# A change to a kernel

A Trainium2 kernel in Tile. Each change is traced through the code before it is run; then its result is given, and at the end why.

## The inputs

From the reference program:

~~~python
D_MODEL = 1024
BATCH = 1
SEQ = 128
DEPTH = 1
DEC_BATCH = 1
DEC_SEQ = 512
PAST_LEN = 128
GRID_W = 64
D_HYENA = 1024
N_HEADS = 16
HEAD_DIM = 64
D_ATTN = N_HEADS * HEAD_DIM
WIN_ROWS_MAX = 8
WIN_COLS = 16
FILTER_EMB = 33
FILTER_BANDS = (FILTER_EMB - 1) // 2
FILTER_HIDDEN = 64
DECAY_TARGET = 1e-2
FAST_DECAY_PCT = 0.3
SLOW_DECAY_PCT = 1.5
MIN_DECAY = math.log(DECAY_TARGET) / SLOW_DECAY_PCT
MAX_DECAY = math.log(DECAY_TARGET) / FAST_DECAY_PCT
DECAY_SHIFT = 0.05
LN_EPS = 1e-5
ALPHA = (2.0 * DEPTH) ** 0.25
BETA = (8.0 * DEPTH) ** -0.25
D_IN = 4 * D_HYENA + 4 * D_ATTN + 2 * D_MODEL
NEG_INF = -1e30
kernel_name = "hyena_natten_gated_deepnorm_step"
_drawn_inputs = setup_inputs
def setup_inputs(seed: int = 0) -> dict:
    key = jax.random.key(seed)
    ks = jax.random.split(key, 24)
    def nrm(k, shape, s):
        return jax.random.normal(k, shape, jnp.float32) * s
    return {
        "x_prompt": nrm(ks[0], (BATCH, SEQ, D_MODEL), 1.0),
        "x_sample": nrm(ks[1], (DEC_BATCH, DEC_SEQ, D_MODEL), 1.0),
        "c": nrm(ks[2], (DEC_BATCH, D_MODEL), 1.0),
        "cache_k": nrm(ks[3], (DEC_BATCH, DEPTH, PAST_LEN, N_HEADS, HEAD_DIM), 1.0),
        "cache_v": nrm(ks[4], (DEC_BATCH, DEPTH, PAST_LEN, N_HEADS, HEAD_DIM), 1.0),
        "c_ctx": nrm(ks[5], (D_MODEL,), 1.0),
        "w_ada": nrm(ks[6], (DEPTH, D_MODEL, 3 * D_MODEL), 0.5 * D_MODEL ** -0.5),
        "b_ada": nrm(ks[7], (DEPTH, 3 * D_MODEL), 0.02),
        "w_in": nrm(ks[8], (DEPTH, D_MODEL, D_IN), D_MODEL ** -0.5),
        "conv_w": nrm(ks[9], (DEPTH, 3, 3 * D_HYENA), 0.5),
        "conv_b": nrm(ks[10], (DEPTH, 3 * D_HYENA), 0.02),
        "filt_w1": nrm(ks[11], (DEPTH, FILTER_EMB, FILTER_HIDDEN), FILTER_EMB ** -0.5),
        "filt_b1": nrm(ks[12], (DEPTH, FILTER_HIDDEN), 0.1),
        "filt_w2": nrm(ks[13], (DEPTH, FILTER_HIDDEN, FILTER_HIDDEN), FILTER_HIDDEN ** -0.5),
        "filt_b2": nrm(ks[14], (DEPTH, FILTER_HIDDEN), 0.1),
        "filt_w3": nrm(ks[15], (DEPTH, FILTER_HIDDEN, 2 * D_HYENA), 0.1 * FILTER_HIDDEN ** -0.5),
        "filt_freq": 1.0 + nrm(ks[16], (DEPTH, 2, FILTER_HIDDEN), 0.1),
        "hyena_d": nrm(ks[17], (DEPTH, D_HYENA), 0.5),
        "rpb": nrm(ks[18], (DEPTH, N_HEADS, 2 * WIN_ROWS_MAX - 1, 2 * WIN_COLS - 1), 0.1),
        "w_bh": nrm(ks[19], (DEPTH, D_HYENA, D_MODEL), BETA * D_HYENA ** -0.5),
        "w_ba": nrm(ks[20], (DEPTH, D_ATTN, D_MODEL), BETA * D_ATTN ** -0.5),
        "w_out": nrm(ks[21], (DEPTH, D_MODEL, D_MODEL), BETA * D_MODEL ** -0.5),
        "ln_g": 1.0 + nrm(ks[22], (DEPTH, D_MODEL), 0.01),
        "ln_b": nrm(ks[23], (DEPTH, D_MODEL), 0.01),
    }
def setup_inputs(seed=0):
    import zlib
    import numpy as np
    out = dict(_drawn_inputs(seed))
    spreads = {}
    factors = {'c': 2.863,
     'cache_k': 8.0,
     'cache_v': 8.0,
     'conv_w': 3.017,
     'conv_b': 8.0,
     'filt_w1': 4.364,
     'filt_b1': 8.0,
     'filt_w2': 4.569,
     'filt_b2': 8.0,
     'filt_w3': 4.2,
     'filt_freq': 8.0,
     'hyena_d': 4.01,
     'rpb': 8.0,
     'w_bh': 3.058,
     'w_ba': 4.928,
     'w_out': 2.879,
     'ln_g': 5.65,
     'ln_b': 5.817}
    for name, (base, spread) in spreads.items():
        noise = np.random.default_rng([zlib.crc32(name.encode()), seed]).standard_normal(out[name].shape)
        drawn = base * np.exp(spread * noise) if base else spread * noise
        out[name] = __import__('jax').numpy.asarray(drawn.astype(out[name].dtype))
    for name, factor in factors.items():
        out[name] = (out[name] * factor).astype(out[name].dtype)
    return out
~~~

## The kernel

This version passes the check below. Parts that the changes do not touch are left out, as marked.

~~~python
import math
from contextlib import ExitStack
import numpy as np
import concourse.bass as bass
import concourse.tile as tile
from concourse import mybir
from concourse._compat import with_exitstack
F32 = mybir.dt.float32
F32R = mybir.dt.float32r
AF = mybir.ActivationFunctionType
ALU = mybir.AluOpType
PSUM = bass.MemoryType.PSUM
D = 1024
LP = 128
LS = 512
NK = 8
NT = 640
HALF = 320
PC = 0
SC = 128
ALPHA = 2.0 ** 0.25
LN_EPS = 1e-5
BIG = 1e30
T_Q, T_K, T_V, T_GA, T_MH, T_MA, T_BH, T_BA, T_WO = 32, 40, 48, 56, 64, 72, 80, 88, 96
KEYW = (24, 32, 32, 24)
TM_OFF = (0, 320, 704)
TM_LEN = 1024
@with_exitstack
def tile_hyena_natten_step(ctx: ExitStack, tc: tile.TileContext, a, o):
    nc = tc.nc
    P = 128
    def f(ap):
        return ap.bitcast(F32)
    def fr(ap):
        return ap.bitcast(F32R)
    def two(t):
        return t.rearrange("p (a b) -> p a b", a=2)
    pinned = [True]
    last = []
    def load_to(dst, src):
        ins = nc.sync.dma_start(dst, src)
        last[:] = [ins]
        if pinned[0]:
            tc.keep_in_program_order(ins)
    def weave(main, side, n_main, n_side):
        done, taken = 0, 0
        for _ in main:
            done += 1
            while taken * n_main < done * n_side:
                if next(side, StopIteration) is StopIteration:
                    break
                taken += 1
        for _ in side:
            pass
    left, right = ctx.enter_context(ExitStack()), ctx.enter_context(ExitStack())
    const = left.enter_context(tc.tile_pool(name="const", bufs=1))
    wp = left.enter_context(tc.tile_pool(name="wp", bufs=2))
    yhp = left.enter_context(tc.tile_pool(name="yhp", bufs=1))
    hp = right.enter_context(tc.tile_pool(name="hp", bufs=1, side="right"))
    ps_mm = ctx.enter_context(tc.tile_pool(name="ps_mm", bufs=2, space=PSUM))
    ps_ax = ctx.enter_context(tc.tile_pool(name="ps_ax", bufs=4, space=PSUM))
    def aux(name):
        return ps_ax.tile([P, 512], F32, tag="aux", name=name)
    def split(dst_h, dst_l, src, eng=None):
        hi = nc.scalar.activation(dst_h, src, AF.Copy)
        return hi, (eng or nc.vector).tensor_tensor(dst_l, src, f(dst_h), op=ALU.subtract)
    def load(name, shape):
        t = const.tile(shape, F32, tag=name, name=name)
        nc.scalar.dma_start(t[:], a[name])
        return t
    def row(pool, tag, name, dt=F32, bufs=NK + 1):
        return pool.tile([P, NT], dt, tag=tag, bufs=bufs, name=name)
    cc = const.tile([P, NK, 2], F32, tag="cc", name="cc")
    load_to(cc[:], a["cc"])
    hH = hp.tile([P, NK, NT], F32R, tag="hH", name="hH")
    hL = hp.tile([P, NK, NT], F32R, tag="hL", name="hL")
    st = const.tile([P, NK, 32], F32, tag="st", name="st")
    mod = const.tile([P, 2, NK, 2], F32, tag="mod", name="mod")
    early, raws, banks = {}, {}, {}
    def wraw(i):
        raws[i] = wp.tile([P, 1024], F32, tag="raw", name=f"raw{i}")
        load_to(raws[i][:], a["wall"][i])
    def wtile(i, eng=None, dst=None):
        if i in early:
            return early.pop(i)
        if i not in raws:
            wraw(i)
        if dst is None:
            wh = wp.tile([P, 1024], F32R, tag="wh", name=f"wh{i}")
            wl = wp.tile([P, 1024], F32R, tag="wl", name=f"wl{i}")
            dst = [wh[:]], [wl[:]]
        raw, n = raws.pop(i), 1024 // len(dst[0])
        for j, (wh, wl) in enumerate(zip(*dst)):
            split(wh, wl, raw[:, n * j : n * j + n], eng)
        return [[w[c // n][:, c % n : c % n + P] for c in range(0, 1024, P)] for w in dst]
    def mm3(out, lh, ll, rh, rl, start=True, stop=True):
        nc.tensor.matmul(out, lh, rh, start=start, stop=False, skip_group_check=True)
        nc.tensor.matmul(out, lh, rl, start=False, stop=False, skip_group_check=True)
        nc.tensor.matmul(out, ll, rh, start=False, stop=stop, skip_group_check=True)
    def bank(i, ps_pair=None):
        if ps_pair:
            return (*ps_pair, None)
        both = ps_mm.tile([P, 2, 512], F32, tag="mm", name=f"mm{i}")
        return both[:, 0], both[:, 1], both
    def accumulate(ps, w, k, xh, xl):
        for wt, x, first, last in ((w[0], xh, True, False), (w[0], xl, False, False), (w[1], xh, False, True)):
            for hf in range(2):
                nc.tensor.matmul(
                    ps[hf][:, :HALF], wt[k], x[:, hf * HALF : (hf + 1) * HALF],
                    start=(first and k == 0), stop=(last and k == NK - 1), skip_group_check=True,
                )
    def proj(i, xh=None, xl=None, eng=None):
        if i in banks:
            return banks.pop(i)
        w = wtile(i, eng)
        ps = bank(i)
        for k in range(NK):
            accumulate(ps, w, k, xh[k] if xh else hH[:, k], xl[k] if xl else hL[:, k])
        return ps
    out = {"yh": {}}
    hy = ctx.enter_context(ExitStack())
    hyc = hy.enter_context(tc.tile_pool(name="hyc", bufs=1, side="right"))
    hid = hyc.tile([P, 640], F32R, tag="hid", name="hid")
    hw = hy.enter_context(tc.tile_pool(name="hw", bufs=1, side="right"))
    hwa_stack = ctx.enter_context(ExitStack())
    hwa = hwa_stack.enter_context(tc.tile_pool(name="hwa", bufs=1))
    def temp(tag, name, bufs=1):
        return hw.tile([P, NT], F32, tag=tag, bufs=bufs, name=name)
    def hidden_loads():
        for name, shape in (("fs1", [64, 2]), ("fw2", [64, P]), ("fs2", [P, 2]), ("fw1", [33, 64])):
            out[name] = const.tile(shape, F32, tag=name, name=name)
            nc.scalar.dma_start(out[name][:], a[name])
        out["zemb"] = temp("u", "zemb", 4)[:33]
        nc.scalar.dma_start(out["zemb"], a["zemb"])
    C1 = 6.28125
    C2 = 0.0019350051879882812
    C3 = float(np.float32(2 * math.pi - C1 - C2))
    MAGIC = 12582912.0
    def sin_layer(n, fs, w, src, dst):
        ar = temp("e", f"arg{n}")[:n]
        kr = temp("plus", f"turns{n}")[:n]
        for hf in range(2):
            hs = slice(hf * 320, hf * 320 + 320)
            ps = aux(f"ps_f{n}{hf}")
            nc.tensor.matmul(ps[:n, :320], w[:], src[:, hs], start=True, stop=True)
            nc.vector.tensor_scalar(ar[:, hs], ps[:n, :320], fs[:n, 0:1], fs[:n, 1:2], op0=ALU.add, op1=ALU.mult)
        nc.vector.tensor_scalar(kr, ar, 1.0 / (2 * math.pi), MAGIC, op0=ALU.mult, op1=ALU.add)
        nc.vector.tensor_scalar_add(kr, kr, -MAGIC)
        for c in (C1, C2, C3):
            nc.vector.scalar_tensor_tensor(ar, kr, -c, ar, op0=ALU.mult, op1=ALU.add)
        nc.vector.tensor_scalar(ar, ar, 3.1415925, -3.1415925, op0=ALU.min, op1=ALU.max)
        nc.scalar.activation(dst, ar, AF.Sin)
    def hidden1():
        out["hf1"] = temp("u", "hf1", 4)[:64]
        sin_layer(64, out["fs1"], out["fw1"], out["zemb"], out["hf1"])
    def hidden2():
        hf2 = temp("minus", "hf2")[:]
        sin_layer(P, out["fs2"], out["fw2"], out["hf1"], hf2)
        nc.scalar.activation(hid[:], hf2, AF.Copy)
        nc.vector.tensor_tensor(hid[64:], hf2[64:], f(hid[64:]), op=ALU.subtract)
    th0 = const.tile([P, 2 * NK], F32, tag="th0", name="th0")
    ccf = cc[:].rearrange("p k c -> p (k c)")
    nc.scalar.activation(th0[:], ccf, AF.Tanh, scale=0.5)
    nc.vector.scalar_tensor_tensor(th0[:], th0[:], 1.0, ccf, op0=ALU.add, op1=ALU.mult)
    nc.gpsimd.memset(st[:], 0.0)
    nc.vector.tensor_scalar_mul(st[:, :, 0:2], th0[:].rearrange("p (k c) -> p k c", c=2), 0.5)
    def ada(ch, ps, raw):
        load_to(raw, a["wada"][ch])
        for t in range(2):
            for j in range(4):
                kt = 4 * t + j
                nc.tensor.matmul(
                    ps[32 * j : 32 * j + 32, :], st[:, kt, :], raw[:, P * kt : P * kt + P],
                    start=(t == 0), stop=(t == 1), skip_group_check=True, tile_position=(0, 32 * j),
                )
    def prologue():
        backlog = []
        def work(n):
            for i, k in backlog[:n]:
                accumulate(banks[i], early[i], k, hH[:, k], hL[:, k])
            del backlog[:n]
        def begin(i, dst=None, ps_pair=None):
            early[i] = wtile(i, dst=dst)
            banks[i] = bank(i, ps_pair)
        for n in ("bss", "sel"):
            out[n] = load(n, a[n].shape)
        nc.vector.tensor_scalar_add(out["bss"][:, 1], out["bss"][:, 1], 1.0)
        hidden_loads()
        for n in ("convw", "hyd", "ident"):
            out[n] = load(n, a[n].shape)
        WORK = ((0, 0, 0), (0, 1, 0), (1, 1, 1), (1, 2, 2), (1, 1, 1), (1, 1, 1), (1, 1, 1), (1, 1, 1))
        ready = []
        for k in range(NK):
            psa = aux(f"adaT{k}")
            wt = hw.tile([P, 2048], F32, tag="XWFXWFXW"[k], name=f"ada{k}")
            for part in range(2):
                ada(part * 8 + k, psa[:, part * P : part * P + P], wt[:, 1024 * part : 1024 * part + 1024])
                work(WORK[k][part])
            row_ = hwa.tile([P, 2 * P], F32, tag="fb", bufs=2, name=f"row{k}")
            nc.scalar.activation(row_[:], psa[:, : 2 * P], AF.Copy)
            xt = row(yhp, "yh", f"xt{k}")
            load_to(xt[:], a["xT"][:, k])
            if k == 0:
                begin(0)
            if k == 1:
                begin(8)
            if k == 2:
                w1 = [row(yhp, "yh", f"w1_{i}", F32R)[:, :512] for i in range(4)]
                begin(1, (w1[:2], w1[2:]), (aux("mm1lo"), aux("mm1hi")))
            if k == 7:
                w9 = hw.tile([P, 2, 1024], F32R, tag="X", name="w9")
                early[9] = wtile(9, dst=([w9[:, 0]], [w9[:, 1]]))
            work(WORK[k][2])
            psm = aux(f"modT{k}")
            for c in range(2):
                nc.tensor.matmul(
                    psm[:, c * 2 : c * 2 + 2], row_[:, c * P : c * P + P], out["sel"][:, 0:2],
                    start=True, stop=True, skip_group_check=True,
                )
            nc.vector.tensor_tensor(
                mod[:, :, k, :], psm[:, 0:4].rearrange("p (s c) -> p s c", s=2),
                out["bss"][:, :, k : k + 1].to_broadcast([P, 2, 2]), op=ALU.add,
            )
            hx = hwa.tile([P, NT], F32, tag="cv", bufs=2, name=f"hx{k}")
            for c, s0, n in ((0, PC, LP), (1, SC, LS)):
                nc.vector.tensor_scalar(
                    hx[:, s0 : s0 + n], xt[:, s0 : s0 + n], mod[:, 1, k, c : c + 1], mod[:, 0, k, c : c + 1],
                    op0=ALU.mult, op1=ALU.add,
                )
            split(hH[:, k], hL[:, k], hx[:], nc.vector if k % 2 else nc.gpsimd)
            if k == 1:
                hidden1()
            if k == 5:
                hidden2()
            ready.append(k)
            backlog += [(i, j) for i, k0 in ((0, 0), (8, 1), (1, 2)) for j in ready if k >= k0 and (j == k or k == k0)]
        load_filter(0)
        dft_consts()
        work(len(backlog))
    dftH = hyc.tile([P, 2, 5, 2, P], F32R, tag="dftH", name="dftH")
    dftL = hyc.tile([P, 2, 5, 2, P], F32R, tag="dftL", name="dftL")
    ndH = hyc.tile([P, 2, P], F32R, tag="ndH", name="ndH")
    ndL = hyc.tile([P, 2, P], F32R, tag="ndL", name="ndL")
    def dft_consts():
        raw = hw.tile([P, 2560], F32, tag="F", name="draw")
        for i in range(2):
            load_to(raw[:, i * 1280 : i * 1280 + 1280], a["dft"][:, i * 1280 : i * 1280 + 1280])
        for i in range(4):
            cs = slice(i * 640, i * 640 + 640)
            for ins in split(dftH[:].rearrange("p a b c d -> p (a b c d)")[:, cs], dftL[:].rearrange("p a b c d -> p (a b c d)")[:, cs], raw[:, cs], nc.gpsimd):
                tc.keep_in_program_order(ins)
        for nd, src in ((ndH, dftH), (ndL, dftL)):
            nc.scalar.activation(nd[:], f(src[:, 0, 3]), AF.Copy, scale=-1.0)
    def dft_pair(ps, cls, c_src, s_src):
        for i, (sh, sl) in enumerate((c_src, s_src)):
            mm3(ps[i], dftH[:, 0, cls, i, :], dftL[:, 0, cls, i, :], sh, sl)
    pre = {}
    def load_decay(q, cls):
        pre[q, cls] = hwa.tile([P, 256], F32, tag="dec", bufs=2, name=f"dec{q}_{cls}")
        load_to(pre[q, cls][:], a["decay"][:, q, cls])
    def load_filter(q):
        pre[q] = hwa.tile([P, 512], F32, tag="sd", bufs=2, name=f"w3_{q}")
        load_to(pre[q][:], a["fw3"][:, q])
        load_decay(q, 0)
        load_decay(q, 2)
    def filter_spectrum(q):
        if q not in pre:
            load_filter(q)
        w3 = pre[q]
        w3h = hwa.tile([P, 512], F32R, tag="w3h", name=f"w3h_{q}")
        w3l = hwa.tile([P, 512], F32R, tag="w3l", name=f"w3l_{q}")
        split(w3h[:], w3l[:], w3[:])
        def src(cls):
            ps = aux(f"fl{q}_{cls}")
            hs = hid[:, cls * P : cls * P + P]
            nc.tensor.matmul(ps[:], hs, w3h[:], start=True, stop=False)
            nc.tensor.matmul(ps[:], hs, w3l[:], start=False, stop=True)
            if (q, cls) not in pre:
                load_decay(q, cls)
            dec = pre[q, cls]
            fb = hwa.tile([P, 2, 256], F32, tag="fb", bufs=2, name=f"fb{q}_{cls}")
            nc.vector.tensor_tensor(fb[:], two(ps[:]), dec[:].unsqueeze(1).to_broadcast([P, 2, 256]), op=ALU.mult)
            if cls in (0, 4):
                nc.gpsimd.memset(fb[0:1, 1, :], 0.0)
            sd = hwa.tile([P, 2, 256], F32, tag="sd", bufs=2, name=f"sd{q}_{cls}")
            nc.gpsimd.tensor_tensor(sd[:, 0], fb[:, 0], fb[:, 1], op=ALU.add)
            nc.gpsimd.tensor_tensor(sd[:, 1], fb[:, 0], fb[:, 1], op=ALU.subtract)
            sh = hw.tile([P, 2, 256], F32R, tag="shl", bufs=4, name=f"sh{q}_{cls}")
            sl = hw.tile([P, 2, 256], F32R, tag="shl", bufs=4, name=f"sl{q}_{cls}")
            split(sh[:], sl[:], sd[:])
            return (sh[:, 0], sl[:, 0]), (sh[:, 1], sl[:, 1])
        s0 = src(0)
        yield
        x = hw.tile([P, 10, 256], F32, tag="F", name=f"F{q}")
        out[f"F{q}"] = x
        pa = aux(f"fa{q}")
        dft_pair((pa[:, 0:256], pa[:, 256:512]), 0, *s0)
        nc.scalar.activation(x[:, 0:6:5], two(pa[:]), AF.Copy)
        yield
        s2 = src(2)
        yield
        pb = aux(f"fb{q}")
        dft_pair((pb[:, 0:256], pb[:, 256:512]), 2, *s2)
        nc.vector.tensor_tensor(x[:, 1:7:5], x[:, 0:6:5], two(pb[:]), op=ALU.add)
        nc.vector.tensor_tensor(x[:, 3:8:4], x[:, 0:6:5], two(pb[:]), op=ALU.subtract)
        yield
        pc = pd = None
        for cls in (1, 3):
            cs, ds = src(cls)
            yield
            first = cls == 1
            if first:
                pc = aux(f"fc{q}")
                pd = aux(f"fd{q}")
            for dst, i, (sh, sl), neg, lead in (
                (pc[:, :256], 0, cs, False, True), (pc[:, 256:], 1, ds, False, False),
                (pd[:, :256], 1, cs, not first, True), (pd[:, 256:], 0, ds, not first, False),
            ):
                lh, ll = (ndH[:, i], ndL[:, i]) if neg else (dftH[:, 0, cls, i], dftL[:, 0, cls, i])
                mm3(dst, lh, ll, sh, sl, start=first and lead, stop=not first)
            yield
        nc.vector.tensor_tensor(x[:, 0:6:5], x[:, 1:7:5], two(pc[:]), op=ALU.add)
        nc.vector.tensor_tensor(x[:, 1:7:5], x[:, 1:7:5], two(pc[:]), op=ALU.subtract)
        nc.vector.tensor_tensor(x[:, 2:9:6], x[:, 3:8:4], two(pd[:]), op=ALU.add)
        nc.vector.tensor_tensor(x[:, 3:8:4], x[:, 3:8:4], two(pd[:]), op=ALU.subtract)
        yield
        s4 = src(4)
        yield
        pp = aux(f"fp{q}")
        dft_pair((pp[:, 0:256], pp[:, 256:512]), 4, *s4)
        nc.scalar.activation(x[:, 4:10:5], two(pp[:]), AF.Copy)
        yield
    N_FILTER = 11
    zss = []
    for i in range(2):
        zs = hwa.tile([P, 644], F32, tag=f"zs{i}", name=f"zs{i}")
        nc.gpsimd.memset(zs[:, 0:1], 0.0)
        nc.gpsimd.memset(zs[:, 129:130], 0.0)
        nc.gpsimd.memset(zs[:, 642:643], 0.0)
        zss.append(zs)
    def conv_tile(i, dst):
        lo, hi, both = proj(i, eng=nc.gpsimd)
        convw = out["convw"]
        zs = zss[0]
        zss.reverse()
        nc.scalar.activation(zs[:, 1:129], lo[:, :LP], AF.Copy)
        nc.scalar.activation(zs[:, 130:322], lo[:, LP:HALF], AF.Copy)
        nc.scalar.activation(zs[:, 322:642], hi[:, :HALF], AF.Copy)
        parts = ((two(dst), both[:, :, :HALF]),) if both else ((dst[:, :HALF], lo[:, :HALF]), (dst[:, HALF:], hi[:, :HALF]))
        for d, z in parts:
            nc.scalar.activation(d, z, AF.Identity, scale=convw[:, i, 1:2], bias=convw[:, i, 3:4])
        for c0, z0, n in ((PC, 0, LP), (SC, 129, LS)):
            for c, sh in ((0, 0), (2, 2)):
                d = dst[:, c0 : c0 + n]
                nc.vector.scalar_tensor_tensor(
                    d, zs[:, z0 + sh : z0 + sh + n], convw[:, i, c : c + 1], d, op0=ALU.mult, op1=ALU.add
                )
    def gate_tile(i, dst, eng=None):
        ps = proj(i, eng=eng)[2]
        nc.scalar.activation(two(dst), ps[:, :, :HALF], AF.Tanh, scale=0.5)
        nc.vector.scalar_tensor_tensor(two(dst), two(dst), 1.0, ps[:, :, :HALF], op0=ALU.add, op1=ALU.mult)
    def quarter_head(q):
        us = []
        out[f"u{q}"] = us
        for i in range(2):
            n = 2 * q + i
            u = hw.tile([P, NT], F32, tag="u", bufs=4, name=f"u{n}")
            x1 = hwa.tile([P, NT], F32, tag="cv", bufs=2, name=f"x1_{n}")
            conv_tile(n, u[:])
            yield
            conv_tile(8 + n, x1[:])
            nc.gpsimd.tensor_tensor(u[:], u[:], x1[:], op=ALU.mult)
            us.append(u)
            yield
    half_done = set()
    def gate_conv(n):
        if n in half_done:
            yh = out["yh"][n]
            nc.gpsimd.tensor_tensor(yh[:], yh[:], out[f"u{n // 2}"][n % 2][:], op=ALU.mult)
        half_done.add(n)
    def quarter_tail(q):
        yh = out["yh"]
        for i in range(2):
            n = 2 * q + i
            x0 = hwa.tile([P, NT], F32, tag="cv", bufs=2, name=f"x0_{n}")
            conv_tile(16 + n, x0[:])
            yield
            yh[n] = row(yhp, "yh", f"yh{n}")
            gate_tile(24 + n, yh[n][:], nc.gpsimd)
            nc.gpsimd.tensor_tensor(yh[n][:], yh[n][:], x0[:], op=ALU.mult)
            gate_conv(n)
            yield
    def long_conv(q):
        us, F, ident = out[f"u{q}"], out[f"F{q}"], out["ident"]
        def src(cls):
            ps = aux(f"ut{q}_{cls}")
            for i in range(2):
                s = us[i][:, SC + cls : SC + LS : 4] if cls < 4 else us[i][:, PC : PC + LP]
                nc.tensor.transpose(ps[:, i * P : i * P + P], s, ident[:])
            uh = hw.tile([P, 256], F32R, tag="uhl", bufs=4, name=f"uh{q}_{cls}")
            ul = hw.tile([P, 256], F32R, tag="uhl", bufs=4, name=f"ul{q}_{cls}")
            split(uh[:], ul[:], ps[:, :256])
            return (uh[:], ul[:]), (uh[:], ul[:])
        X = hw.tile([P, 10, 256], F32, tag="X", name=f"X{q}")
        e = hw.tile([P, 4, 256], F32, tag="e", name=f"e_X{q}")
        plus = hw.tile([P, 4, 256], F32, tag="plus", name=f"pl_X{q}")
        minus = hw.tile([P, 4, 256], F32, tag="minus", name=f"mi_X{q}")
        for g in range(2):
            srcs = [src(2 * g), src(2 * g + 1)]
            yield
            pc = aux(f"c{g}_X{q}")
            psn = aux(f"s{g}_X{q}")
            for i in range(2):
                dft_pair((pc[:, 256 * i : 256 * i + 256], psn[:, 256 * i : 256 * i + 256]), 2 * g + i, *srcs[i])
            if g == 0:
                nc.scalar.activation(e[:, 0:2], two(pc[:]), AF.Copy)
                nc.scalar.activation(e[:, 2:4], two(psn[:]), AF.Copy)
            else:
                nc.vector.tensor_tensor(plus[:, 0:2], e[:, 0:2], two(pc[:]), op=ALU.add)
                nc.vector.tensor_tensor(minus[:, 0:4:3], e[:, 0:2], two(pc[:]), op=ALU.subtract)
                nc.vector.tensor_tensor(plus[:, 2:4], e[:, 2:4], two(psn[:]), op=ALU.add)
                nc.vector.tensor_tensor(minus[:, 1:3], e[:, 2:4], two(psn[:]), op=ALU.subtract)
            yield
        s4 = src(4)
        pp = aux(f"p_X{q}")
        dft_pair((pp[:, 0:256], pp[:, 256:512]), 4, *s4)
        nc.scalar.activation(X[:, 4:10:5], two(pp[:]), AF.Copy)
        nc.vector.tensor_tensor(X[:, 0:6:5], plus[:, 0:4:2], plus[:, 1:4:2], op=ALU.add)
        nc.vector.tensor_tensor(X[:, 1:7:5], plus[:, 0:4:2], plus[:, 1:4:2], op=ALU.subtract)
        yield
        nc.vector.tensor_tensor(X[:, 2:9:6], minus[:, 0:2], minus[:, 2:4], op=ALU.add)
        nc.vector.tensor_tensor(X[:, 3:8:4], minus[:, 0:2], minus[:, 2:4], op=ALU.subtract)
        yield
        W = hw.tile([P, 10, 256], F32, tag="W", name=f"W{q}")
        nc.vector.tensor_tensor(W[:, 0:5], X[:, 0:5], F[:, 5:10], op=ALU.mult)
        nc.gpsimd.tensor_tensor(W[:, 5:10], X[:, 5:10], F[:, 0:5], op=ALU.mult)
        yield
        nc.vector.tensor_tensor(X[:], X[:], F[:], op=ALU.mult)
        yield
        R = out[f"R{q}"] = X
        out[f"W{q}"] = W
# ... lines 442 to 444 left out
    def long_conv_back(q):
        us, ident, hyd, R, W = out[f"u{q}"], out["ident"], out["hyd"], out[f"R{q}"], out[f"W{q}"]
        ab = hw.tile([P, 4, 256], F32, tag="plus", name=f"ab{q}")
        gd = hw.tile([P, 4, 256], F32, tag="minus", name=f"gd{q}")
# ... lines 449 to 462 left out
        ye = hw.tile([P, 4, 256], F32, tag="e", name=f"ye{q}")
        yp = hw.tile([P, 256], F32, tag="minus", name=f"yep{q}")
        for g, rs_ in enumerate(((0, 2), (1, 3), (4,))):
            pb = aux(f"yb{q}_{g}")
            dst = ye[:, 2 * g : 2 * g + 2] if g < 2 else yp[:]
            for i, r in enumerate(rs_):
                s = pq[:, r : r + 6 : 5] if r < 4 else R[:, 4:10:5]
                ph = hw.tile([P, 2, 256], F32R, tag="shl", bufs=4, name=f"ph{q}_{r}")
                pl = hw.tile([P, 2, 256], F32R, tag="shl", bufs=4, name=f"pl{q}_{r}")
# ... lines 472 to 498 left out
    N_CONV, N_BACK = 10, 9
    def braid(x, y):
        gens = [x, y]
        while gens:
            for g in list(gens):
                if next(g, StopIteration) is StopIteration:
                    gens.remove(g)
                else:
                    yield
    def chain(*gens):
        for g in gens:
            yield from g
# ... lines 511 to 519 left out
    def rows(h):
        return slice(64 * h, 64 * h + 64)
    KP = slice(768, 896)
    def blocked(ps, name, keys=False):
        t = out["slots_l"].tile([P, 896 if keys else 640], F32, tag="blk", bufs=2, name=name)
        if keys:
            ck = a["ck"][int(name[2:])]
            load_to(t[:, 0:P], ck)
            load_to(t[:, 640:768], ck)
        nc.scalar.activation(t[:, KP] if keys else t[:, :LP], ps[:, 0, PC : PC + LP], AF.Copy)
        dst = t[:, P : P + LS].rearrange("p (b r c) -> p r b c", b=8, r=8)
        nc.scalar.activation(dst[:, 0:3], ps[:, 0, SC:HALF].rearrange("p (r b c) -> p r b c", r=3, b=8), AF.Copy)
        nc.scalar.activation(dst[:, 3:8], ps[:, 1, :320].rearrange("p (r b c) -> p r b c", r=5, b=8), AF.Copy)
        return t
    def blk(b, n):
        return slice(LP + 64 * b, LP + 64 * (b + n))
    SLOT = dict(q0=NT, q1=NT, kh0=896, kh1=896, kl0=896, kl1=896, v=768)
    def slot(j, tag, dt, name):
        pool = out["slots_l"] if j % 2 == 0 else out["slots_r"]
        return pool.tile([P, SLOT[tag]], dt, tag=tag, name=name)
    def qkv_pair(j):
# ... lines 541 to 543 left out
        for h in range(2):
# ... lines 545 to 549 left out
            )
            q.append(t)
        yield
        kb = blocked(proj(T_K + j)[2], f"kb{j}", True)
        nc.sync.dma_start(o["new_kT"][j], kb[:, KP])
        for h in range(2):
# ... lines 556 to 560 left out
            for d in range(2):
                nc.vector.tensor_tensor(tl[rows(d)], src, f(th[rows(h)]), op=ALU.subtract)
            kk.append((th, tl))
        yield
        vb = blocked(proj(T_V + j)[2], f"vb{j}")
# ... lines 566 to 577 left out
    def hand_over():
        yield from quarter_tail(3)
        hwa_stack.close()
        out["slots_l"] = left.enter_context(tc.tile_pool(name="slots_l", bufs=1))
        yield from qkv_pair(0)
# ... lines 583 to 585 left out
    yap = tail.enter_context(tc.tile_pool(name="yap", bufs=1, side="right"))
    ya = [row(yap, "ya", f"ya{j}") for j in range(NK)]
    ac = ctx.enter_context(ExitStack())
    at = ac.enter_context(tc.tile_pool(name="at", bufs=1, side="right"))
    out["slots_r"] = at
    mask = at.tile([P, 640], F32, tag="mask", name="mask")
    load_to(mask[:], a["mask"])
    tms = []
    for i in range(2):
        tm = at.tile([P, TM_LEN], F32, tag=f"tm{i}", name=f"tm{i}")
        for c in (0, 576, 896):
            nc.gpsimd.memset(tm[:, c : c + P], 0.0)
        tms.append(tm)
    def bias_tile(hd):
        tb = at.tile([P, 256], F32, tag="tb", bufs=2, name=f"tb{hd}")
        load_to(tb[:], a["rpbT"][hd])
        tm = tms[hd % 2]
        for off, m0, n, t0 in ((TM_OFF[0] + P, 0, 192, 64), (TM_OFF[1], 192, 256, 0), (TM_OFF[2], 448, 192, 0)):
            nc.gpsimd.tensor_tensor(tm[:, off : off + n], mask[:, m0 : m0 + n], tb[:, t0 : t0 + n], op=ALU.subtract)
        return tm
    CHUNKS = (
        ((0, P, 192), (4, 64, 128), (None, P, 0)),
# ... lines 608 to 611 left out
    SPANS = (
# ... lines 613 to 617 left out
    def probs(q, kk, tm, b, name):
# ... lines 619 to 627 left out
        p = at.tile([P, 384], F32, tag="p", bufs=6, name=f"p{name}")
        sm = at.tile([P, 3], F32, tag="sm", bufs=8, name=f"sm{name}")
# ... lines 630 to 634 left out
        nc.gpsimd.tensor_scalar_mul(p[:, :n], p[:, :n], sm[:, 2:3])
        return p
    def transposed(p, b, name):
        pt = aux(f"pt{name}")
        for i, (g, k, c0) in enumerate(CHUNKS[b]):
            nc.tensor.transpose(pt[:, i * P : i * P + P], p[:, c0 : c0 + P], ident[:])
        ptS = at.tile([P, 384], F32, tag="pts", bufs=4, name=f"pts{name}")
        nc.scalar.activation(ptS[:], pt[:, :384], AF.Copy)
        return ptS
    def pvm(dst, lhs, rhs, start, stop):
        nc.tensor.matmul(dst, lhs, rhs, start=start, stop=stop, skip_group_check=True)
    def attend(j):
        q, kk = out[f"qkv{j}"]
        v = out[f"v{j}"]
        cv = at.tile([P, P], F32, tag="cacheV", bufs=2, name=f"cv{j}")
        load_to(cv[:], a["cv"][:, j * P : j * P + P])
        tm = [bias_tile(2 * j + h) for h in range(2)]
        ops = None
        def finish(b, ps):
            nonlocal ops
            if ops is None:
                ops = aux(f"o{j}")
            pts = [transposed(ps[h], b, f"{j}_{h}_{b}") for h in range(2)]
            for i, (g, k, _) in enumerate(CHUNKS[b]):
                for h in range(2):
                    lhs = cv[:, rows(h)] if g is None else v[:k, g * P + 64 * h : g * P + 64 * h + 64]
                    pvm(ops[rows(h), b * P : b * P + P], lhs, pts[h][:k, i * P : i * P + P], i == 0, i == 2)
# ... lines 662 to 666 left out
        p = at.tile([P, 2, P], F32, tag="p", bufs=6, name=f"pp{j}")
        sm = at.tile([P, 3, 2], F32, tag="smp", bufs=2, name=f"smp{j}")
# ... lines 669 to 683 left out
        ptS = at.tile([P, 2 * P], F32, tag="pts", bufs=4, name=f"ptsp{j}")
# ... lines 685 to 702 left out
    N_ATT = 11
    def gate_a(j):
        out[f"sg{j}"] = sg = at.tile([P, NT], F32, tag="sg", bufs=2, name=f"sg{j}") if j else row(yhp, "yh", "sg0")
        gate_tile(T_GA + j, sg[:])
        yield
    def mix_h():
        for n, tag in enumerate(("q0", "q1", "kh0", "kh1", "kl0", "kl1", "v", "blk")):
            ps = proj(T_MH + n)[2]
            if tag == "blk":
                th = out["slots_l"].tile([P, NT], F32, tag="blk", bufs=2, name="m7")
            else:
                th = slot(0, tag, F32, f"mh{n}")
            nc.scalar.activation(two(th[:, :NT]), ps[:, :, :HALF], AF.Tanh, scale=0.5)
            out[f"mh{n}"] = th
            yield
# ... lines 718 to 725 left out
    mp = tail.enter_context(tc.tile_pool(name="mp", bufs=1, side="right"))
    lp = left.enter_context(tc.tile_pool(name="lp", bufs=1))
    gpart = lp.tile([P, D], F32, tag="gpart", name="gpart")
    yhH = [row(lp, "yhH", f"yhH{n}", F32R, NK) for n in range(NK)]
    yhL = []
    for n in range(NK):
        yhL.append(row(yhp, "yh", f"yhL{n}", F32R))
        split(yhH[n][:], yhL[n][:], yh[n][:], nc.gpsimd if n % 3 == 2 else None)
    yaH = [row(mp, "yaH", f"yaH{n}", F32R, NK) for n in range(NK)]
    yaL = []
    def gate_rows():
        for pair in range(2):
            ps = aux(f"gate{pair}")
            for i in range(4):
                raw = wp.tile([P, D], F32, tag="raw", name=f"gate{pair}{i}")
                ada(16 + 4 * pair + i, ps[:, i * P : i * P + P], raw[:])
                yield
            nc.scalar.activation(gpart[:, pair * 512 : pair * 512 + 512], ps[:], AF.Copy)
    side = gate_rows()
    for n in range(NK):
        th = out[f"mh{n}"][:, :NT]
        ps = proj(T_BH + n, yhH, yhL)[2]
        nc.vector.scalar_tensor_tensor(two(th), two(th), 1.0, ps[:, :, :HALF], op0=ALU.add, op1=ALU.mult)
        yaL.append(row(yap, "ya", f"yaL{n}", F32R))
        split(yaH[n][:], yaL[n][:], ya[n][:], nc.gpsimd)
        next(side, None)
    mH, mL = yhH, yhL
    gbc = lp.tile([P, 2, D], F32, tag="gbc", name="gbc")
    eps = lp.tile([P, 1], F32, tag="eps", name="eps")
    nc.gpsimd.memset(eps[:], LN_EPS)
    def gate_bias():
        selr = lp.tile([P, 2], F32R, tag="selr", name="selr")
        nc.scalar.activation(selr[:], sel[:], AF.Copy, scale=0.25)
        b0 = wp.tile([P, D], F32, tag="raw", name="b0")
        load_to(b0[:], a["rows"][0:1].to_broadcast([P, D]))
        gt = out["slots_l"].tile([P, 2, 384], F32R, tag="blk", bufs=2, name="gt")
        for c0, n in ((0, 384), (384, 384), (768, 256)):
# ... lines 763 to 770 left out
    def mix_a(n):
        ps = proj(T_MA + n)[2]
        th = mp.tile([P, NT], F32, tag="th", bufs=2, name=f"mta{n}")
        nc.scalar.activation(two(th[:]), ps[:, :, :HALF], AF.Tanh, scale=0.5)
        return th
    nxt = mix_a(0)
    for n in range(NK):
# ... lines 778 to 786 left out
    woh = lp.tile([P, D], F32R, tag="woh", name="woh")
    wol = lp.tile([P, D], F32R, tag="wol", name="wol")
    wohH = hp.tile([P, 5, D], F32R, tag="hH", name="wohH")
    wolH = hp.tile([P, 5, D], F32R, tag="hL", name="wolH")
    for k in range(NK):
        raw = wp.tile([P, D], F32, tag="raw", name=f"wo{k}")
        load_to(raw[:], a["wall"][T_WO + k])
        if k == 0:
            wo.append((woh[:], wol[:]))
        elif k < 6:
            wo.append((wohH[:, k - 1], wolH[:, k - 1]))
        else:
            wh = wp.tile([P, D], F32R, tag="wh", name=f"woh{k}")
            wl = wp.tile([P, D], F32R, tag="wl", name=f"wol{k}")
            wo.append((wh[:], wl[:]))
        split(*wo[k], raw[:])
    tail.close()
    fin = ctx.enter_context(tc.tile_pool(name="fin", bufs=1, side="right"))
    bc = fin.tile([P, 2, D], F32, tag="bc", name="bc")
    def out_tile(t, split_cols):
# ... lines 807 to 810 left out
        else:
            ps = ps_mm.tile([P, 2, 512], F32, tag="mm", name=f"out{t}")
            parts = [[(ps[:, hf], hf * 512, 512) for hf in range(2)]]
        for part in parts:
            for k in range(NK):
                wh, wl = wo[k]
                for m, w, first, last in ((mH, wh, True, False), (mH, wl, False, False), (mL, wh, False, True)):
                    for dst, c, n in part:
                        ins = nc.tensor.matmul(
                            dst, m[k][:, c0 : c0 + P], w[:, c : c + n],
                            start=(first and k == 0), stop=(last and k == NK - 1), skip_group_check=True,
                        )
                        if split_cols and first and k == 0:
                            tc.keep_in_program_order(ins)
        return [x for part in parts for x in part]
    def norm_tile(t, ps, last):
        x = fin.tile([P, D], F32, tag="x", bufs=2, name=f"x{t}")
        load_to(x[:], a["xB"][t])
        r = fin.tile([P, D], F32, tag="r", bufs=2, name=f"r{t}")
        st6 = fin.tile([P, 3, 6], F32, tag="st6", bufs=2, name=f"st6_{t}")
# ... lines 831 to 836 left out
        mv = fin.tile([P, 5], F32, tag="mv", bufs=2, name=f"mv{t}")
# ... lines 838 to 857 left out
    for i in range(2):
        load_to(bc[:, i], a["rows"][i + 1 : i + 2].to_broadcast([P, D]))
    for t in range(5):
        ps = out_tile(t, ((0, 512), (512, 256), (768, 256)) if t == 4 else ())
        norm_tile(t, ps, t == 4)
def _host_constants():
    f32 = np.float32
    zs, decs = [], []
    for L in (LS, LP):
# ... lines 867 to 876 left out
        else:
            zs.append(z)
            decs.append(dec)
    zemb = np.ascontiguousarray(np.concatenate(zs, 0).T)
    decay = np.stack(decs).reshape(5, 128, 4, 256).transpose(1, 2, 0, 3)
    k = np.arange(128) + 0.5
# ... lines 883 to 898 left out
    for m0, w, lo in ((0, 24, np.maximum(qc - 8, 0)), (192, 32, qc), (448, 24, 8 + np.minimum(qc - 8, 0))):
# ... lines 900 to 902 left out
        mask[:, m0 : m0 + 8 * w][ok] = 0.0
    c = dict(zemb=zemb, decay=decay, dft=dft.reshape(128, -1), sel=sel, mask=mask, ident=np.eye(128))
    return {n: np.ascontiguousarray(v, dtype=f32) for n, v in c.items()}
def _linspace(start, stop, n):
    f32 = np.float32
    step = np.arange(n - 1, dtype=f32) / f32(n - 1)
    out = f32(start) * (f32(1) - step) + f32(stop) * step
    return np.concatenate([out, [f32(stop)]]).astype(f32)
def _layout(inp):
    g = {n: np.asarray(v) for n, v in inp.items()}
    x = np.concatenate([g["x_prompt"][0], g["x_sample"][0]], axis=0)
    def ktiles(w):
        n = w.shape[1] // 128
        return w.reshape(8, 128, n, 128).transpose(2, 1, 0, 3).reshape(n, 128, 1024)
    w_in = g["w_in"][0]
    wall = np.concatenate(
# ... lines 919 to 922 left out
    fr = g["filt_freq"][0]
    fs2 = np.stack([b2, fr[1]], axis=1)
    w2 = g["filt_w2"][0]
    convw = np.concatenate([g["conv_w"][0], g["conv_b"]], axis=0).reshape(4, 24, 128).transpose(2, 1, 0)
# ... lines 927 to 931 left out
    out = dict(
        xT=x.T.reshape(8, 128, 640).transpose(1, 0, 2), xB=x.reshape(5, 128, 1024),
        cc=np.stack([g["c_ctx"], g["c"][0]], axis=1).reshape(8, 128, 2).transpose(1, 0, 2),
        wada=ktiles(g["w_ada"][0]), bss=b_ada[:2048].reshape(2, 8, 128).transpose(2, 0, 1),
        rows=np.stack([b_ada[2048:], g["ln_g"][0], g["ln_b"][0]]),
        wall=wall, convw=convw, hyd=g["hyena_d"][0].reshape(8, 128).T,
        fw1=g["filt_w1"][0], fw2=np.concatenate([w2, w2], axis=1), fw3=np.concatenate([w3, w3], axis=0),
        fs1=np.stack([b1, fr[0]], axis=1), fs2=np.concatenate([fs2, fs2], axis=0),
        rpbT=rpbT, ck=ck, cv=g["cache_v"][0, 0].reshape(128, 1024),
    )
    return {n: np.ascontiguousarray(v) for n, v in out.items()}
_OUTS = dict(y=(5, 128, 1024), new_kT=(8, 128, 128), new_v=(128, 1024))
def kernel(**inputs):
# ... lines 945 to 948 left out
    a = {n: nc.dram_tensor(n, v.shape, mybir.dt.from_np(v.dtype), kind="ExternalInput").ap() for n, v in arrays.items()}
    o = {n: nc.dram_tensor(n, s, F32, kind="ExternalOutput").ap() for n, s in _OUTS.items()}
# ... lines 951 to 954 left out
    new_k = np.ascontiguousarray(r["new_kT"].reshape(1024, 128).T).reshape(1, 1, 128, 16, 64)
    return (
        np.ascontiguousarray(y[:128]).reshape(1, 128, 1024), np.ascontiguousarray(y[128:]).reshape(1, 512, 1024),
        new_k, r["new_v"].reshape(1, 1, 128, 16, 64),
    )
~~~

## The check

Each version is built for the chip and then run in the instruction-level simulator with its race detector on. The run must end, and the outputs must be finite and agree with the reference within bounds. A version can fail by a data race, a semaphore race, a deadlock, NaN or inf, wrong values, a read of memory that it has not written, or a refusal by the build. The simulator fills memory that was never written with NaN and refuses most reads of bytes that still belong to an earlier tile. Tile gives a tile its slot at its first write; tiles of one tag take their slots in the order in which the code first writes them, while other ready work may be reordered; a deadlock over slots is found when the kernel is built.

## Change 1, to the kernel above

~~~diff
--- before.py
+++ after.py
@@ -64,10 +64,10 @@
     def split(dst_h, dst_l, src, eng=None):
         hi = nc.scalar.activation(dst_h, src, AF.Copy)
         return hi, (eng or nc.vector).tensor_tensor(dst_l, src, f(dst_h), op=ALU.subtract)
+    smalls = []
     def load(name, shape):
-        t = const.tile(shape, F32, tag=name, name=name)
-        nc.scalar.dma_start(t[:], a[name])
-        return t
+        out[name] = const.tile(shape, F32, tag=name, name=name)
+        smalls.append((out[name][:], a[name]))
     def row(pool, tag, name, dt=F32, bufs=NK + 1):
         return pool.tile([P, NT], dt, tag=tag, bufs=bufs, name=name)
     cc = const.tile([P, NK, 2], F32, tag="cc", name="cc")
@@ -127,11 +127,10 @@
     def temp(tag, name, bufs=1):
         return hw.tile([P, NT], F32, tag=tag, bufs=bufs, name=name)
     def hidden_loads():
-        for name, shape in (("fs1", [64, 2]), ("fw2", [64, P]), ("fs2", [P, 2]), ("fw1", [33, 64])):
-            out[name] = const.tile(shape, F32, tag=name, name=name)
-            nc.scalar.dma_start(out[name][:], a[name])
+        for name, shape in (("fw1", [33, 64]), ("fs1", [64, 2]), ("fw2", [64, P]), ("fs2", [P, 2])):
+            load(name, shape)
         out["zemb"] = temp("u", "zemb", 4)[:33]
-        nc.scalar.dma_start(out["zemb"], a["zemb"])
+        smalls.append((out["zemb"], a["zemb"]))
     C1 = 6.28125
     C2 = 0.0019350051879882812
     C3 = float(np.float32(2 * math.pi - C1 - C2))
@@ -166,6 +165,8 @@
     nc.vector.tensor_scalar_mul(st[:, :, 0:2], th0[:].rearrange("p (k c) -> p k c", c=2), 0.5)
     def ada(ch, ps, raw):
         load_to(raw, a["wada"][ch])
+        if smalls:
+            load_to(*smalls.pop(0))
         for t in range(2):
             for j in range(4):
                 kt = 4 * t + j
@@ -183,13 +184,12 @@
             early[i] = wtile(i, dst=dst)
             banks[i] = bank(i, ps_pair)
         for n in ("bss", "sel"):
-            out[n] = load(n, a[n].shape)
-        nc.vector.tensor_scalar_add(out["bss"][:, 1], out["bss"][:, 1], 1.0)
+            load(n, a[n].shape)
         hidden_loads()
         for n in ("convw", "hyd", "ident"):
-            out[n] = load(n, a[n].shape)
-        WORK = ((0, 0, 0), (0, 1, 0), (1, 1, 1), (1, 2, 2), (1, 1, 1), (1, 1, 1), (1, 1, 1), (1, 1, 1))
-        ready = []
+            load(n, a[n].shape)
+        WORK = ((0, 0, 0), (0, 0, 0), (0, 1, 0), (1, 1, 1), (1, 2, 2), (1, 1, 1), (1, 1, 1), (1, 1, 1))
+        ready, late = [], []
         for k in range(NK):
             psa = aux(f"adaT{k}")
             wt = hw.tile([P, 2048], F32, tag="XWFXWFXW"[k], name=f"ada{k}")
@@ -198,6 +198,8 @@
                 work(WORK[k][part])
             row_ = hwa.tile([P, 2 * P], F32, tag="fb", bufs=2, name=f"row{k}")
             nc.scalar.activation(row_[:], psa[:, : 2 * P], AF.Copy)
+            if k == 0:
+                nc.vector.tensor_scalar_add(out["bss"][:, 1], out["bss"][:, 1], 1.0)
             xt = row(yhp, "yh", f"xt{k}")
             load_to(xt[:], a["xT"][:, k])
             if k == 0:
@@ -233,9 +235,12 @@
             if k == 5:
                 hidden2()
             ready.append(k)
-            backlog += [(i, j) for i, k0 in ((0, 0), (8, 1), (1, 2)) for j in ready if k >= k0 and (j == k or k == k0)]
+            arrive = [(i, j) for i, k0 in ((0, 0), (8, 1), (1, 2)) for j in ready if k >= k0 and (j == k or k == k0)]
+            backlog += late
+            late = arrive
         load_filter(0)
         dft_consts()
+        backlog += late
         work(len(backlog))
     dftH = hyc.tile([P, 2, 5, 2, P], F32R, tag="dftH", name="dftH")
     dftL = hyc.tile([P, 2, 5, 2, P], F32R, tag="dftL", name="dftL")
~~~

### Trace

1. The diff, hunk by hunk.
- Hunk 1: `load` no longer issues a DMA. It stores the `const` tile in `out[name]` and appends `(dst, src)` to the new list `smalls`.
- Hunk 2: `hidden_loads` goes through `load` in the order fw1, fs1, fw2, fs2, then queues `zemb` (pool `hw`, tag "u", 4 slots).
- Hunk 3: each `ada` call pops one entry and issues it through `load_to` (sync queue, pinned in program order).
- Hunk 4: bss, sel, convw, hyd and ident are queued, the `+1.0` on `bss[:, 1]` leaves this place, `WORK` is shifted by one trip, and `late` is added.
- Hunk 5: the `+1.0` reappears at `k == 0`, after the `row_` copy.
- Hunk 6: backlog items arrive one trip late, and the last batch is added before the final `work`.

2. Queue contents. The appends give: 0 bss, 1 sel, 2 fw1, 3 fs1, 4 fw2, 5 fs2, 6 zemb, 7 convw, 8 hyd, 9 ident, ten entries in all. The prologue calls `ada` twice per trip (`for part in range(2)`), and each call pops one entry:
- k=0: bss, sel
- k=1: fw1, fs1
- k=2: fw2, fs2
- k=3: zemb, convw
- k=4: hyd, ident

The 16 prologue calls exceed ten entries, so the list is empty by k=4 and `gate_rows` pops nothing. `smalls` and `out` are both bound before `prologue` runs.

3. Is bss written before its reads? The DMA is traced in `ada` at k=0, part 0. `tensor_scalar_add(out["bss"][:, 1], ...)` follows both `ada` calls of trip 0 and runs once, under `if k == 0`. The reader `out["bss"][:, :, k : k + 1].to_broadcast(...)` comes later in the same trip. The traced order is write, add, read, so Tile records both read-after-write dependencies. On VectorE the add follows the `st` scaling and precedes the `mod` write. It has one SBUF input, so it cannot be the first instruction of a two-quadrant hang pair, and the VectorE instructions traced before it read their SBUF inputs from partition 0.

4. Is sel written before `out["sel"][:, 0:2]` feeds the `psm` matmul? It is popped at k=0, part 1, and the matmul sits after both parts. The load comes first.

5. What does `hidden1` read, and when? It runs under `if k == 1: hidden1()`, a line the diff leaves alone, and calls `sin_layer(64, out["fs1"], out["fw1"], out["zemb"], out["hf1"])`. fw1 and fs1 are popped in the two `ada` calls of k=1, before the end of that trip, so both are covered. zemb is entry 6 and is popped at k=3, part 0, two trips later. At the end of k=1 four entries are gone: bss, sel, fw1 and fs1.

6. Who writes zemb before its first read? The reads are `nc.tensor.matmul(ps[:n, :320], w[:], src[:, hs], start=True, stop=True)` with `src = out["zemb"]`, partitions 0..32, columns 0:320 and then 320:640. The only writer under that name was `nc.scalar.dma_start(out["zemb"], a["zemb"])`, which hunk 2 replaces with an append. `temp` only declares the tile. Tile derives dependencies from the access history in trace order, and at these matmuls the history of `zemb` holds no write. The DMA traced at k=3 is therefore a write after these reads and is ordered behind them. Reordering of ready work cannot bring it forward, because the edge points the other way. The matmuls read 33 × 640 floats that nothing has written.

7. Where that leads. Tile assigns a slot at the first write, and here a read precedes it. The printed lines do not show how the builder treats such a tile, so no refusal is inferred. At run time the first access to `zemb` reads unwritten SBUF. If that read went through, NaN would pass into `ar` and `kr` and reach the clamp `op0=ALU.min, op1=ALU.max`. The Trainium skill does not say what min and max do with NaN. In either case `hf1`, then `hid` (through `hidden2` at k=5), then every filter spectrum would be independent of the true embedding. The faulty read comes before all of these.

8. Slots of tag "u". The first writes are now `hf1` (k=1), `zemb` (k=3), then `u0` and `u1` in `quarter_head(0)`. That is four tiles for four slots. `hf1` is released after `hidden2` and `zemb` after its late DMA, and neither depends on a later "u" tile, so `u2` and `u3` find slots without a cycle.

9. `hidden2` at k=5 reads fs2 and fw2, popped at k=2, which is earlier. convw (k=3) is read in `conv_tile`, and hyd and ident (k=4) in the long convolution. The call of `prologue` and the driver loop are left out (lines 511 to 519). Inside `prologue` no printed line reads those three tiles.

10. The backlog, run by hand. The arrivals are: k=0 gives (0,0); k=1 gives (0,1), (8,0), (8,1); k=2 gives (0,2), (8,2), (1,0), (1,1), (1,2); k=3..7 give three each. The total is 1+3+5+15 = 24 = 3 × NK. With the delay:
- End of k=0: backlog 0.
- End of k=1: backlog 1. `WORK[1]` is all zeros.
- k=2 takes 1, then 3 join: backlog 3.
- k=3 takes 3, then 5 join: backlog 5.
- k=4 takes 1+2+2 = 5, then 3 join.
- k=5, 6 and 7 each take 3 and gain 3.
- After k=7 the backlog holds the k=6 batch, `backlog += late` adds the k=7 batch, and `work(6)` drains both.

The items worked are 1+3+5+9+6 = 24. The list is first-in first-out, so j=0 (`start=first and k == 0`) leads each bank and j=7 (`stop`) closes it. Each bank is opened by `begin` at k=0, 1 or 2, before its first item, and `hH[:, j]` is written in trip j, before use.

11. PSUM slots of "aux" (4). `mm1lo` and `mm1hi` are first written by item (1,0), now at k=4, part 0, after `adaT4` has been started. From then on they hold two slots. The other two serve `adaT`, `modT` and the two `ps_f` tiles of `hidden2`, each released by its ScalarE or VectorE reader within the trip. `modT4` is first written by a matmul that reads `row_`, so it waits for the copy that is the last access to `adaT4` and can take that slot. No cycle forms.

12. The sync queue. The small loads are float32 to float32 with no cast, which is legal on HWDGE. Pinned in order, the zemb load at k=3 blocks later loads until the k=1 matmuls finish, and what those matmuls depend on (fw1 and an "aux" slot among it) is traced before that load. The queue moves on. SBUF use is unchanged, since the same tiles are declared.

13. Weighing. The bss, sel, fw and fs loads precede their readers, the backlog adds up to 24 in valid order, and the slots show no cycle. One fault is certain on every schedule: `hidden1` at k=1 reads `zemb`, whose load is traced only at k=3. NaN or wrong filter values would only follow from that read, and a build refusal of a tile read before it has a slot is possible but not shown by the printed lines. The forecast is a failure at the first `sin_layer` matmul, as a read of memory never written.

Verdict before the run: it reads memory that it has not written, or goes out of bounds (chance of passing: 3 in 100).

### Result

The version read memory that it had not written, or went out of bounds.

~~~text
RuntimeError: Attempt to read data for sbuf tensor zemb_114 (id: 25) accessed memory that's uninitialized
~~~

## Trying a fix

Steps 5 and 6 found this: `zemb_114` is the tile `zemb`, and the uninitialized read is the first `sin_layer` matmul's. The repair needs `hidden1` behind the pop at k=3; queue order alone cannot help, since bss, sel, fw1, fs1 and zemb exceed four pops.

~~~diff
--- before.py
+++ after.py
@@ -231,5 +231,5 @@
                 )
             split(hH[:, k], hL[:, k], hx[:], nc.vector if k % 2 else nc.gpsimd)
-            if k == 1:
+            if k == 3:
                 hidden1()
             if k == 5:
~~~

At the end of k=3 fw1, fs1 and zemb have all been popped, so each load is traced before its read; `hidden2` at k=5 still follows `hf1`. Tag "u" is again written zemb first. The two `ps_f` tiles of `hidden1` come before `mm1lo` and `mm1hi`, first written at k=4, part 1 by `WORK`, so four "aux" slots suffice. The remaining risk is a second fault in left-out lines that use `load`. Chance of passing: 92 in 100.

The patched version passed the check.

The run confirms that the failing read is gone and that the left-out lines hid no second fault that the check sees; the patched version was not run on a chip. The patch cures the fault, because `hidden1` is now traced after the zemb load. It gives up the call's early place at k=1. Loading zemb by its own `load_to` before the loop would be another place to mend (not run), so a later `hidden1` is one repair, and the try's word "needs" was too strict.

## Why change 1 failed

The deciding rule comes from the code: a queued load is traced only where `ada` pops it and calls `load_to`, and Tile's dependencies follow that traced order. An append to `smalls` records no write. In the passing kernel `hidden_loads` issued its DMAs before the loop, which put a write before every read of those tiles in `sin_layer`.

The result on a chip would be at fault too: the failing version feeds stale SBUF bytes to the first filter layer in place of the embedding (not run).

The trace in hindsight. Steps 5 and 6 decided it. Step 11 has one false detail: at k=4 the backlog is (0,2), (8,2), (1,0), (1,1), (1,2) and `WORK[4]` is (1, 1, 1) before the change and (1, 2, 2) after it, so part 0 takes only (0,2), and item (1,0) first writes `mm1lo` and `mm1hi` at part 1, not part 0. The verdict did not rest on it.

The result settles the doubt of steps 7 and 13: the build accepted a tile read before its first write, and the simulator stopped at that read, so the min/max handling of NaN never mattered. The backlog of step 10 recounts to 24; the patch leaves it untouched, and the patched version passes in the simulator. Step 9 rested on left-out lines, the call of `prologue` and the driver loop, and said so. Step 12 described events after the failing read, which the failing run did not reach.

To carry over. When immediate loads become a queue drained one entry per call, list the point in the traced order at which each entry is popped and compare it with the point of that tile's first reader, including readers on lines the diff leaves alone.
